# A change to a kernel

A Trainium2 kernel in Tile for eight cores. Each change is traced through the code before it is run; then its result is given, and at the end why.

## The inputs

From the reference program:

~~~python
D_MODEL = 1024
BATCH = 1
SEQ = 1024
DEPTH = 1
N_NSA_HEADS = 8
N_KV_HEADS = 2
GQA_GROUP = N_NSA_HEADS // N_KV_HEADS
HEAD_DIM = 64
NSA_WIDTH = N_NSA_HEADS * HEAD_DIM
KV_WIDTH = N_KV_HEADS * HEAD_DIM
N_BRANCHES = 3
N_GATES = N_BRANCHES * N_NSA_HEADS
CMP_BLOCK = 32
CMP_STRIDE = 16
CMP_HIDDEN = 4 * HEAD_DIM
SLC_BLOCK = 64
SLC_TOPK = 16
N_LOCAL_BLOCKS = 2
WINDOW = 512
Q_BLOCK = 128
GMLP_WIDTH = D_MODEL - NSA_WIDTH
N_GMLP_GROUPS = 8
GMLP_GROUP_DIM = GMLP_WIDTH // N_GMLP_GROUPS
GMLP_CHUNK = 128
IN_WIDTH = NSA_WIDTH + 6 * KV_WIDTH + N_GATES + 2 * GMLP_WIDTH
D_FF = ((8 * D_MODEL + 3 * 256 - 1) // (3 * 256)) * 256
N_BUCKETS = 32
REL_MAX_DISTANCE = 128
RMS_EPS = 1e-6
LN_EPS = 1e-5
kernel_name = "nsa_gmlp_parallel_hybrid"
gather_blocks = jax.vmap(jax.vmap(lambda blocks, ix: blocks[ix]))
_drawn_inputs = setup_float32
def setup_float32(seed: int = 0) -> dict:
    key = jax.random.key(0)
    ks = jax.random.split(key, 20)
    f32 = jnp.float32
    L = DEPTH
    def nrm(k, shape, scale):
        return jax.random.normal(k, shape, f32) * scale
    def gain(k, shape):
        return 1.0 + 0.05 * jax.random.normal(k, shape, f32)
    return {
        "x": nrm(ks[0], (BATCH, SEQ, D_MODEL), 1.0),
        "rel_bias": nrm(ks[1], (N_BUCKETS, N_NSA_HEADS), 0.5),
        "norm_mix_pre": gain(ks[2], (L, D_MODEL)),
        "norm_mix_post": gain(ks[3], (L, D_MODEL)),
        "norm_ffn_pre": gain(ks[4], (L, D_MODEL)),
        "norm_ffn_post": gain(ks[5], (L, D_MODEL)),
        "w_in": nrm(ks[6], (L, D_MODEL, IN_WIDTH), D_MODEL ** -0.5),
        "cmp_pos_k": nrm(ks[7], (L, CMP_BLOCK, HEAD_DIM), 0.1),
        "cmp_w1_k": nrm(ks[8], (L, CMP_BLOCK * HEAD_DIM, CMP_HIDDEN), (CMP_BLOCK * HEAD_DIM) ** -0.5),
        "cmp_w2_k": nrm(ks[9], (L, CMP_HIDDEN, HEAD_DIM), CMP_HIDDEN ** -0.5),
        "cmp_pos_v": nrm(ks[10], (L, CMP_BLOCK, HEAD_DIM), 0.1),
        "cmp_w1_v": nrm(ks[11], (L, CMP_BLOCK * HEAD_DIM, CMP_HIDDEN), (CMP_BLOCK * HEAD_DIM) ** -0.5),
        "cmp_w2_v": nrm(ks[12], (L, CMP_HIDDEN, HEAD_DIM), CMP_HIDDEN ** -0.5),
        "gmlp_ln_g": gain(ks[13], (L, GMLP_WIDTH)),
        "gmlp_ln_b": nrm(ks[14], (L, GMLP_WIDTH), 0.02),
        "gmlp_w_s": nrm(ks[15], (L, N_GMLP_GROUPS, GMLP_CHUNK, GMLP_CHUNK), GMLP_CHUNK ** -0.5),
        "gmlp_b_s": gain(ks[16], (L, N_GMLP_GROUPS, GMLP_CHUNK)),
        "w_out": nrm(ks[17], (L, D_MODEL, D_MODEL), D_MODEL ** -0.5),
        "w_gate_up": nrm(ks[18], (L, D_MODEL, 2 * D_FF), D_MODEL ** -0.5),
        "w_down": nrm(ks[19], (L, D_FF, D_MODEL), D_FF ** -0.5),
    }
def setup_float32(seed=0):
    import zlib
    import numpy as np
    out = dict(_drawn_inputs(seed))
    spreads = {}
    factors = {'cmp_pos_k': 8.0, 'gmlp_ln_b': 6.888}
    for name, (base, spread) in spreads.items():
        noise = np.random.default_rng([zlib.crc32(name.encode()), seed]).standard_normal(out[name].shape)
        drawn = base * np.exp(spread * noise) if base else spread * noise
        out[name] = jnp.asarray(drawn.astype(out[name].dtype))
    for name, factor in factors.items():
        out[name] = (out[name] * factor).astype(out[name].dtype)
    return out
def setup_inputs():
    return {k: jnp.asarray(v).astype(jnp.bfloat16) for k, v in setup_float32(0).items()}
~~~

## The kernel

This version passes the check below.

~~~python
import math
import numpy as np
import ml_dtypes
import concourse.bass as bass
from concourse import mybir
ACT = mybir.ActivationFunctionType
OP = mybir.AluOpType
AX = mybir.AxisListType
BF = mybir.dt.bfloat16
F32 = mybir.dt.float32
PSUM = bass.MemoryType.PSUM
DRAM = bass.MemoryType.DRAM
ALL = [list(range(8))]
NEG = -1e30
def input_shard_spec():
    return {
        "x": (None, ("core_a", "core_b", "hbm"), None),
        "rel_bias": (None, ("core_a", "core_b", "hbm")),
    }
def _bucket(d):
    n = np.maximum(d, 0)
    nf = np.maximum(n, 16).astype(np.float32)
    large = 16 + (np.log(nf / np.float32(16)) / np.float32(math.log(8.0)) * np.float32(16)).astype(np.int32)
    return np.where(n < 16, n, np.minimum(large, 31))
def _consts():
    eye = np.eye(128, dtype=np.float32)
    anti63 = np.zeros((128, 64), np.float32)
    for p in range(63):
        anti63[p, 62 - p] = 1
    oh = np.zeros((128, 128), np.float32)
    b = _bucket(np.arange(128))
    for n in range(128):
        oh[b[n], n] += 1
        oh[31, n] -= 1
    oh[32] = 1
    ohr = oh[:, ::-1]
    misc = np.concatenate([eye, eye[:, ::-1], anti63, oh, ohr], 1).astype(ml_dtypes.bfloat16)
    e8 = np.zeros((8, 512), np.float32)
    for g in range(8):
        e8[g, g * 64:(g + 1) * 64] = 1
    return misc, e8.astype(ml_dtypes.bfloat16)
def kernel(tc, ins, outs):
    nc = tc.nc
    out = outs[0]
    V, S, G, T, SY = nc.vector, nc.scalar, nc.gpsimd, nc.tensor, nc.sync
    x_d = ins["x"][0]
    w_in = ins["w_in"][0]
    c_misc, c_e8 = _consts()
    misc_d = nc.inline_tensor(c_misc, "c_misc")
    e8_d = nc.inline_tensor(c_e8, "c_e8")
    with tc.sbuf_pool(name="sb", bufs=1) as P, tc.psum_pool(name="ps", bufs=2) as Q, \
            tc.tile_pool(name="dr", bufs=1, space=DRAM) as D, tc.manual_schedule():
        def sb(name, shape, dt=BF, **kw):
            return P.tile(shape, dt, name=name, **kw)
        def psA(dt=F32):
            return Q.tile([128, 1024], F32, name="psA", tag="A", bufs=2)
        def psB(shape=(128, 512), dt=F32, tag="B"):
            return Q.tile(list(shape), dt, name="ps" + tag, tag=tag, bufs=2)
        def mm(o, l, r, start=True, stop=True):
            return T.matmul(o, l, r, start=start, stop=stop)
        def load(dst, src, after=None, eng=SY):
            d = eng.dma_start(dst, src)
            if after is not None:
                tc.add_manual_dep(d.ins, after.ins.name,
                                  mybir.DependencyInfo(mybir.DependencyClass.Sync, mybir.DependencyReason.DATA),
                                  reason="bulk load behind an exchange")
            return d
        xt = sb("xt", [128, 1024])
        load(xt[:], x_d)
        misc = sb("misc", [128, 576])
        load(misc[:], misc_d[:], eng=S)
        nc.scalar.preload_act_table(ACT.Exp)
        ident, anti, anti63 = misc[:, 0:128], misc[:, 128:256], misc[0:63, 256:319]
        oh, ohr = misc[0:33, 320:448], misc[0:33, 448:576]
        tab = sb("tab", [32, 1])
        gp = sb("gp", [16, 128])
        load(gp[0:8, :], ins["norm_mix_pre"][0].rearrange("(k p) -> k p", p=128))
        load(gp[8:16, :], ins["norm_ffn_pre"][0].rearrange("(k p) -> k p", p=128))
        load(tab[:], ins["rel_bias"][:, :], eng=S)
        wA = sb("wA", [128, 8, 1304], tag="wA")
        wB = sb("wB", [128, 8, 1024], tag="wB")
        w_in3 = w_in.rearrange("(k p) c -> p k c", p=128)
        load(wA[:, :, 0:512], w_in3[:, :, 0:512])
        load(wA[:, :, 768:1304], w_in3[:, :, 768:1304])
        load(wA[:, :, 512:768], w_in3[:, :, 512:768])
        load(wB[:, :, 512:1024], w_in3[:, :, 1816:2328])
        warm = sb("warm", [128, 128])
        V.memset(warm[:], 0.0)
        mhalf = sb("mhalf", [128, 1], F32)
        G.memset(mhalf[:], -0.5)
        tl = sb("tl", [33, 20])
        G.memset(tl[:], 0.0)
        G.memset(tl[32:33, 0:8], NEG)
        G.memset(tl[32:33, 19:20], NEG)
        edge = sb("edge", [128, 128])
        G.memset(edge[:], 0.0)
        G.affine_select(out=edge[:], in_=edge[:], pattern=[[-1, 128]], compare_op=OP.is_gt, fill=NEG, base=0,
                        channel_multiplier=1)
        def spin(n, ps):
            for _ in range(n):
                mm(ps[:, 0:512].rearrange("p (a b) -> p a b", a=4), warm[:], warm[:].unsqueeze(1).to_broadcast([128, 4, 128]))
        wps = psB(tag="V")
        spin(7, wps)
        junk = sb("junk", [128, 1024], tag="junk")
        ss = sb("ss", [128, 2], F32)
        S.activation(junk[:, 0:512], xt[:, 0:512], ACT.Square, accum_out=ss[:, 0:1])
        V.scalar_tensor_tensor(junk[:, 512:1024], xt[:, 512:1024], 1.0, xt[:, 512:1024], OP.mult, OP.mult,
                               accum_out=ss[:, 1:2])
        rs = sb("rs", [128, 1], F32)
        def rstd(dst, s2, eps=1e-6):
            V.scalar_tensor_tensor(dst, s2[:, 0:1], 1024 * eps, s2[:, 1:2], OP.add, OP.add)
            G.tensor_tensor(dst, dst, mhalf[:], OP.pow)
        rstd(rs[:], ss)
        pg = psB((128, 16), BF)
        T.transpose(pg[:], gp[:], ident[0:16, 0:16])
        g8 = sb("g8", [128, 16], F32)
        V.tensor_scalar(g8[:], pg[:], 32.0, None, OP.mult)
        xs = sb("xs", [128, 1024], tag="xs")
        V.tensor_scalar(xs[:], xt[:], rs[:], None, OP.mult)
        spin(3, wps)
        v2 = sb("v2", [128, 8, 134], tag="v2")
        G.memset(v2[:, :, 64:65], 1.0)
        G.memset(v2[:, :, 129:134], 1.0)
        vc = sb("vc", [63, 65])
        G.memset(vc[:, 64:65], 1.0)
        xT = sb("xT", [128, 8, 128], tag="xT")
        def transp(dst, src, gains):
            for h in range(2):
                pt = psB((128, 4, 128), BF, tag="BV"[h])
                for k in range(4):
                    T.transpose(pt[:, k, :], src[:, (h * 4 + k) * 128:(h * 4 + k + 1) * 128], ident)
                if h == 0:
                    V.tensor_tensor(dst[:, 0:4], pt[:], gains[:, 0:4].unsqueeze(2).to_broadcast([128, 4, 128]), OP.mult)
                else:
                    for k in range(4):
                        S.mul(dst[:, 4 + k, :], pt[:, k, :], gains[:, 4 + k:5 + k])
        transp(xT, xs, g8[:, 0:8])
        V.tensor_copy(tl[0:32, 8:9], tab[:])
        V.tensor_copy(tl[0:32, 18:19], tab[:])
        pw = psB(tag="B")
        mm(pw[0:16, 0:128], tl[:, 0:16], oh)
        mm(pw[32:36, 0:128], tl[:, 16:20], ohr)
        wfs = sb("wfs", [36, 128])
        V.tensor_copy(wfs[0:16], pw[0:16, 0:128])
        V.tensor_copy(wfs[32:36], pw[32:36, 0:128])
        wf = D.tile([16, 128], BF, name="wf")
        wr = D.tile([4, 128], BF, name="wr")
        SY.dma_start(wr[:], wfs[32:36])
        SY.dma_start(wf[:], wfs[0:16])
        hk = sb("hk", [128, 2, 128])
        SY.dma_start(hk[:, 0, :], bass.AP(wr.tensor, 256, [[1, 128], [1, 128]]))
        SY.dma_start(hk[:, 1, :], bass.AP(wr.tensor, 128, [[1, 128], [1, 128]]))
        cb = sb("cb", [63, 1024])
        SY.dma_start(cb[:], bass.AP(wf.tensor, 1, [[16, 63], [1, 1024]]))
        posr = sb("posr", [32, 128])
        load(posr[:, 0:64], ins["cmp_pos_k"][0], eng=S)
        load(posr[:, 64:128], ins["cmp_pos_v"][0], eng=S)
        bs = sb("bs", [8, 128])
        load(bs[:], ins["gmlp_b_s"][0], eng=S)
        e8 = sb("e8", [8, 512])
        load(e8[:], e8_d[:], eng=S)
        tq = sb("tq", [128, 8, 128], tag="h1a")
        tk = sb("tk", [128, 8, 128], tag="h1b")
        t2 = sb("t2", [128, 2, 8, 128], tag="t2")
        recQ = sb("recQ", [128, 2, 8, 128])
        recK = sb("recK", [128, 8, 128])
        c2 = sb("c2", [128, 2, 1040])
        rv = sb("rv", [128, 8, 134])
        lo, hi = slice(0, 64), slice(64, 128)
        V.memset(recQ[hi, 0], 0.0)
        V.memset(recQ[lo, 1], 0.0)
        spin(2, wps)
        pq = psA()[:].rearrange("p (t h f) -> p t h f", t=2, h=4)
        for t in range(4):
            for k in range(8):
                mm(pq[:, t // 2, t % 2, :], wA[:, k, t * 128:(t + 1) * 128], xT[:, k, :], k == 0, k == 7)
        tq4 = tq[:].rearrange("p (t e) f -> p t e f", e=2)
        for t in range(2):
            for e, src in enumerate((lo, hi)):
                for dst in (lo, hi):
                    if t == 0:
                        V.tensor_scalar(tq4[dst, 0:2, e, :], pq[src, t, 0:2, :], 0.125, None, OP.mult)
                    else:
                        S.mul(tq4[dst, 2:4, e, :], pq[src, t, 0:2, :], 0.125)
        pk = psB((128, 2, 128), tag="V")
        for t, c in enumerate((768, 1024)):
            for k in range(8):
                mm(pk[:, t, :], wA[:, k, c:c + 128], xT[:, k, :], k == 0, k == 7)
        ck = sb("ck", [128, 2, 128])
        V.tensor_copy(ck[:], pk[:])
        for t, dst in enumerate((lo, hi)):
            for g, src in enumerate((lo, hi)):
                V.tensor_copy(tk[dst, g * 4:g * 4 + 4, :], ck[src, t, :].unsqueeze(1).to_broadcast([64, 4, 128]))
        with tc.collective(replica_groups=ALL, shared_outs=[recQ[:], recK[:], c2[:], rv[:]], sems=3) as cc:
            n0 = 0
            for br, rows in enumerate((lo, hi)):
                n0 += cc.remote_dma_broadcast_einops(recQ[rows, br], tq[rows], remote_sem=cc.sems[0],
                                                     rearrange="R p S f -> S p R f")
            n0 += cc.remote_dma_broadcast_einops(recK[:], tk[:], remote_sem=cc.sems[0], rearrange="R p S f -> S p R f")
            pc = psB((128, 2, 128))
            for t, c in enumerate((512, 640)):
                for k in range(8):
                    mm(pc[:, t, :], wA[:, k, c:c + 128], xT[:, k, :], k == 0, k == 7)
            cv = sb("cv", [128, 2, 128])
            V.tensor_copy(cv[:], pc[:])
            for dst in (lo, hi):
                for g, src in enumerate((lo, hi)):
                    V.tensor_copy(t2[dst, :, g * 4:g * 4 + 4, :], cv[src].unsqueeze(2).to_broadcast([64, 2, 4, 128]))
            pv = psB((128, 2, 256), tag="V")
            for k in range(8):
                mm(pv[:, 0, 0:128], xT[:, k, :], wA[:, k, 896:1024], k == 0, k == 7)
            for k in range(8):
                mm(pv[:, 0, 128:256], xT[:, k, :], wA[:, k, 1152:1280], k == 0, k == 7)
            for k in range(8):
                mm(pv[:, 1, 0:24], xT[:, k, :], wA[:, k, 1280:1304], k == 0, k == 7)
            gt = sb("gt", [128, 24], F32)
            S.activation(gt[:], pv[:, 1, 0:24], ACT.Tanh, scale=0.5)
            for b in range(2):
                dst = v2[:, :, b * 65:b * 65 + 64].rearrange("p (g r) d -> p g r d", g=2)
                src = pv[:, 0, b * 128:(b + 1) * 128].rearrange("p (g d) -> p g d", g=2)
                for g in range(2):
                    S.copy(dst[:, g], src[:, g, :].unsqueeze(1).to_broadcast([128, 4, 64]))
            V.tensor_scalar(v2[:, :, 130:133], gt[:].rearrange("p (h b) -> p h b", b=3), 0.5, 0.5, OP.mult, OP.add)
            n1 = 0
            for half, off in ((lo, 16), (hi, 0)):
                for kv in range(2):
                    n1 += cc.remote_dma_broadcast_einops(
                        c2[half, kv, off:off + 1024].rearrange("p (r f) -> p r f", r=8), t2[half, kv],
                        remote_sem=cc.sems[1], rearrange="R p S f -> S p R f")
            n2 = cc.remote_dma_broadcast_einops(rv[:], v2[:], remote_sem=cc.sems[2], rearrange="R p S f -> S p R f")
            trig_c = cc.last_trigger
            cc.wait_inc(cc.sems[0], n0, acquire=[recQ[:], recK[:]])
            cc.wait_inc(cc.sems[1], n1, acquire=[c2[:]])
            cc.wait_inc(cc.sems[2], n2, acquire=[rv[:]])
        load(wB[:, :, 0:512], w_in3[:, :, 1304:1816], trig_c)
        lng = sb("lng", [128, 2, 512], tag="lng")
        load(lng[:, 0, :], ins["gmlp_ln_g"][0:1, :].partition_broadcast(128), trig_c)
        load(lng[:, 1, :], ins["gmlp_ln_b"][0:1, :].partition_broadcast(128), trig_c)
        w1 = {}
        w2 = {}
        for n in "kv":
            w1[n] = sb("w1" + n, [128, 16, 256], tag="w1" + n)
            src = ins["cmp_w1_" + n][0].rearrange("(b p d) h -> b d p h", b=2, p=16)
            for b in range(2):
                load(w1[n][b * 64:(b + 1) * 64], src[b], trig_c)
            w2[n] = sb("w2" + n, [128, 2, 64])
            load(w2[n][:], ins["cmp_w2_" + n][0].rearrange("(t p) d -> p t d", p=128), trig_c)
        wsr = sb("wsr", [128, 8, 128], tag="wsr")
        load(wsr[:], ins["gmlp_w_s"][0].rearrange("g t s -> t g s"), trig_c)
        wo = sb("wo", [128, 8, 1024], tag="wo")
        load(wo[:], ins["w_out"][0].rearrange("(k p) c -> p k c", p=128), trig_c)
        gpost = sb("gpost", [128, 2, 1024])
        load(gpost[:, 0, :], ins["norm_mix_post"][0:1, :].partition_broadcast(128), trig_c)
        load(gpost[:, 1, :], ins["norm_ffn_post"][0:1, :].partition_broadcast(128), trig_c)
        wgu = ins["w_gate_up"][0].rearrange("(k p) c -> p k c", p=128)
        FW = [512] * 5 + [256]
        wg, wu = [], []
        def load_gu(c, after):
            w = FW[c]
            wt = sb(f"wgu{c}", [128, 2, 8, w], tag=("wgu0", "wgu1", "wgu2", "wgu3", "wB", "w1v")[c])
            load(wt[:, 0], wgu[:, :, c * 512:c * 512 + w], after)
            load(wt[:, 1], wgu[:, :, 2816 + c * 512:2816 + c * 512 + w], after)
            wg.append(wt[:, 0])
            wu.append(wt[:, 1])
        for c in range(3):
            load_gu(c, trig_c)
        pp = psB((64, 64), BF)
        T.transpose(pp[:, 0:32], posr[:, 0:64], ident[0:32, 0:32])
        T.transpose(pp[:, 32:64], posr[:, 64:128], ident[0:32, 0:32])
        pos = sb("pos", [64, 2, 32])
        V.tensor_copy(pos[:], pp[:].rearrange("p (k f) -> p k f", k=2))
        zu = sb("zu", [128, 512], tag="ob1")
        zv = sb("zv", [128, 512], tag="ob0")
        gx = {}
        def gproj_a(c):
            pu = psB(tag="V")
            for k in range(8):
                mm(pu[:], xT[:, k, :], wB[:, k, c - 1304:c - 792], k == 0, k == 7)
            xu = sb(f"xu{c}", [128, 512], tag=f"sg{c > 1304}")
            sq = sb(f"xq{c}", [128, 512], F32, tag="xs")
            S.copy(xu[:], pu[:])
            S.activation(sq[:], pu[:], ACT.Square)
            G.tensor_scalar(sq[:], sq[:], 0.044715, 1.0, OP.mult, OP.add)
            G.tensor_tensor(sq[:], sq[:], xu[:], OP.mult)
            gx[c] = xu, sq
        def gproj_b(c):
            xu, sq = gx[c]
            S.activation(sq[:], sq[:], ACT.Tanh, scale=math.sqrt(2 / math.pi))
            if c == 1304:
                V.scalar_tensor_tensor(zu[:], sq[:], 1.0, xu[:], OP.add, OP.mult)
                return
            V.scalar_tensor_tensor(sq[:], sq[:], 1.0, xu[:], OP.add, OP.mult)
            bst = sb("bst", [128, 6], F32)
            mv = sb("mv", [128, 2], F32)
            lr = sb("lr", [128, 1], F32)
            V.bn_stats(bst[:], sq[:])
            V.bn_aggr(mv[:], bst[:])
            V.tensor_scalar(lr[:], mv[:, 1:2], 4e-5, None, OP.add)
            G.tensor_tensor(lr[:], lr[:], mhalf[:], OP.pow)
            zn = sb("zn", [128, 512], tag="zn")
            V.tensor_scalar(zn[:], sq[:], mv[:, 0:1], lr[:], OP.subtract, OP.mult)
            G.tensor_tensor(zn[:], zn[:], lng[:, 0, :], OP.mult)
            G.tensor_tensor(zv[:], zn[:], lng[:, 1, :], OP.add)
        wsT = sb("wsT", [128, 8, 128])
        mixed = sb("mixed", [128, 1024], tag="h1b")
        mT = sb("mT", [128, 8, 128])
        def spatial_a():
            G.affine_select(out=wsr[:], in_=wsr[:], pattern=[[0, 8], [-1, 128]], compare_op=OP.is_ge, fill=0.0, base=0,
                            channel_multiplier=1)
        def spatial_a2():
            pws = psB((128, 8, 128), BF)
            for g in range(8):
                T.transpose(pws[:, g, :], wsr[:, g, :], ident)
            S.copy(wsT[:], pws[:])
        def spatial_b():
            psv = psB(tag="V")
            for g in range(8):
                sl = slice(g * 64, (g + 1) * 64)
                mm(psv[:, sl], wsT[:, g, :], zv[:, sl], True, False)
                mm(psv[:, sl], bs[:], e8[:, sl], False, True)
            V.scalar_tensor_tensor(mixed[:, 512:1024], psv[:], 0.5, zu[:], OP.mult, OP.mult)
        def spatial_c():
            pm = psB((128, 4, 128), BF, tag="V")
            for k in range(4):
                T.transpose(pm[:, k, :], mixed[:, 512 + k * 128:512 + (k + 1) * 128], ident)
            S.copy(mT[:, 4:8, :], pm[:])
        negm = sb("negm", [128, 3, 8], F32)
        kc = sb("kc", [64, 64])
        osw = sb("osw", [128, 8, 64], F32, tag="lng")
        oc = sb("oc", [128, 8, 64], F32, tag="wsr")
        oall = sb("oall", [128, 8, 64])
        units = [(br, i) for i in (7, 6, 1, 0, 5, 4, 3, 2) for br in range(2)]
        P_, PT_, A_ = {}, {}, {}
        def count(u):
            br, i = u
            return i + 1 if br == 0 else min(i, 4) + 1
        def logits(u):
            br, i = u
            cnt = count(u)
            A = psA()
            near = min(2, cnt)
            def qk(n, start, stop):
                mm(A[:, n * 128:(n + 1) * 128], recQ[:, br, i, :], recK[:, i - n, :], start, stop)
            for n in range(2, cnt):
                cut = br == 1 and n == 4
                qk(n, True, not cut)
            if br == 1 and cnt == 5:
                mm(A[:, 512:640], edge[:], ident, False, True)
            mm(A[:, 0:near * 128], anti, hk[:, 0:near, :].rearrange("p n f -> p (n f)"), True, False)
            for n in range(near):
                qk(n, False, n == near - 1)
            A_[u] = A
        def rowmax(u):
            br, i = u
            V.tensor_reduce(negm[:, br, i:i + 1], A_[u][:, 0:count(u) * 128], AX.X, OP.max, negate=True)
        def expo(u):
            br, i = u
            cnt = count(u)
            P_[u] = sb(f"P{br}", [128, (8, 5)[br], 128], tag=f"P{br}", bufs=2)
            S.activation(P_[u][:, 0:cnt, :], A_[u][:, 0:cnt * 128].rearrange("p (n f) -> p n f", f=128), ACT.Exp,
                         bias=negm[:, br, i:i + 1])
        def flip(u):
            br, i = u
            cnt = count(u)
            tp = psB((128, 8, 128), BF)
            for n in range(cnt):
                T.transpose(tp[:, n, :], P_[u][:, n, :], ident)
            PT_[u] = sb(f"PT{br}", [128, (8, 5)[br], 128], tag=f"PT{br}", bufs=2)
            (S.copy if br == 0 else V.tensor_copy)(PT_[u][:, 0:cnt, :], tp[:, 0:cnt, :])
        av = {}
        def avs(u):
            br, i = u
            if i % 2 and br == 0:
                av[0] = psB((128, 2, 2, 65), tag="V")
            a = av[0]
            cnt = count(u)
            for n in range(cnt):
                mm(a[:, i % 2, br, :], PT_[u][:, n, :], rv[:, i - n, br * 65:br * 65 + 65], n == 0, n == cnt - 1)
            if i % 2 == 0 and br == 1:
                den = sb("den", [128, 2, 2], F32, tag="den", bufs=2)
                V.tensor_scalar(den[:], a[:, :, :, 64], 1e-30, None, OP.max)
                V.reciprocal(den[:], den[:])
                V.tensor_tensor(den[:], den[:], rv[:, i:i + 2, 131:133], OP.mult)
                o = sb("ob", [128, 2, 2, 64], F32, tag="ob", bufs=2)
                V.tensor_tensor(o[:], a[:, :, :, 0:64], den[:].unsqueeze(3).to_broadcast([128, 2, 2, 64]), OP.mult)
                G.tensor_tensor(osw[:, i:i + 2, :], o[:, :, 0, :], o[:, :, 1, :], OP.add)
                if i == 2:
                    for j in (4, 2):
                        G.tensor_tensor(oall[:, j:j + 2, :], osw[:, j:j + 2, :], oc[:, j:j + 2, :], OP.add)
        cx = {}
        def comp_a():
            V.tensor_copy(c2[lo, :, 1024:1040], pos[:, :, 0:16])
            V.tensor_copy(c2[hi, :, 1024:1040], pos[:, :, 16:32])
        def comp_b(kv):
            if kv == 0:
                cx["hp"] = psB((128, 4, 64), tag="V")
            n = "kv"[kv]
            blk = c2[:, kv, 16:1040].rearrange("p (c f) -> p c f", f=16)
            for t in range(2):
                for p in range(16):
                    mm(cx["hp"][:, kv * 2 + t, :], w1[n][:, p, t * 128:(t + 1) * 128], blk[:, :, p], p == 0, p == 15)
        def comp_c():
            hp = cx["hp"]
            hb = sb("hb", [128, 4, 63], F32, tag="junk")
            bias = sb("hbias", [128, 4], F32)
            V.tensor_copy(bias[:], hp[:, :, 63])
            V.tensor_tensor(hb[:], hp[:, :, 0:63], bias[:].unsqueeze(2).to_broadcast([128, 4, 63]), OP.add)
            sq = sb("sq", [128, 4, 63], F32, tag="zn")
            G.tensor_tensor(sq[:], hb[:], hb[:], OP.mult)
            G.tensor_scalar(sq[:], sq[:], 0.044715, 1.0, OP.mult, OP.add)
            G.tensor_tensor(sq[:], sq[:], hb[:], OP.mult)
            cx["hb"], cx["sq"] = hb, sq
        def comp_d():
            hb, sq = cx["hb"], cx["sq"]
            S.activation(sq[:], sq[:], ACT.Tanh, scale=math.sqrt(2 / math.pi))
            hg = sb("hg", [128, 4, 63])
            V.scalar_tensor_tensor(hg[:], sq[:], 1.0, hb[:], OP.add, OP.mult)
            pc = psB((64, 2, 64), tag="V")
            for t in range(2):
                mm(pc[:, 0, 0:63], w2["k"][:, t, :], hg[:, t, :], t == 0, t == 1)
            for t in range(2):
                mm(pc[0:63, 1, :], hg[:, 2 + t, :], w2["v"][:, t, :], t == 0, t == 1)
            V.tensor_scalar(kc[:, 0:63], pc[:, 0, 0:63], 0.5, None, OP.mult)
            V.tensor_scalar(vc[:, 0:64], pc[0:63, 1, :], 0.5, None, OP.mult)
        def cb_a():
            Ac = psB((128, 8, 64), tag="V")
            for i in range(8):
                mm(Ac[:, i, 0:63], recQ[lo, 0, i, :], kc[:, 0:63], True, False)
                mm(Ac[:, i, 0:63], cb[:, i * 128:(i + 1) * 128], anti63, False, True)
            V.tensor_reduce(negm[:, 2, :], Ac[:, :, 0:63], AX.X, OP.max, negate=True)
            V.memset(negm[0:31, 2, 0:1], 0.0)
            lc = sb("lc", [128, 8, 63], F32, tag="junk")
            V.tensor_tensor(lc[:], Ac[:, :, 0:63], negm[:, 2, :].unsqueeze(2).to_broadcast([128, 8, 63]), OP.add)
            cx["Pc"] = sb("Pc", [128, 8, 63], tag="zn")
            S.activation(cx["Pc"][:], lc[:], ACT.Exp)
        def cb_b():
            tp = psB((128, 8, 128), BF)
            for i in range(8):
                T.transpose(tp[0:63, i, :], cx["Pc"][:, i, :], ident)
            cx["PTc"] = sb("PTc", [63, 8, 128], tag="xs")
            S.copy(cx["PTc"][:], tp[0:63])
        def cb_c():
            for g in range(2):
                a = psB((128, 4, 65), tag="V")
                for n in range(4):
                    mm(a[:, n, :], cx["PTc"][:, g * 4 + n, :], vc[:])
                den = sb("denc", [128, 4], F32, tag="denc", bufs=2)
                V.tensor_scalar(den[:], a[:, :, 64], 1e-30, None, OP.max)
                V.reciprocal(den[:], den[:])
                V.tensor_tensor(den[:], den[:], rv[:, g * 4:g * 4 + 4, 130], OP.mult)
                V.tensor_tensor(oc[:, g * 4:g * 4 + 4], a[:, :, 0:64], den[:].unsqueeze(2).to_broadcast([128, 4, 64]),
                                OP.mult)
        def cb_d():
            G.tensor_tensor(oall[:, 6:8, :], osw[:, 6:8, :], oc[:, 6:8, :], OP.add)
            G.tensor_tensor(oall[:, 0:2, :], osw[:, 0:2, :], oc[:, 0:2, :], OP.add)
        fill = {0: [lambda: gproj_a(1816)], 2: [lambda: gproj_b(1816)], 4: [lambda: gproj_a(1304)],
                6: [lambda: gproj_b(1304), comp_a], 7: [lambda: comp_b(0)], 8: [lambda: comp_b(1), comp_c],
                10: [comp_d, spatial_a], 11: [cb_a], 12: [spatial_a2], 13: [cb_b], 14: [cb_c, cb_d], 15: [spatial_b],
                16: [spatial_c]}
        for n in range(len(units) + 3):
            if n < len(units):
                logits(units[n])
                rowmax(units[n])
            if 0 <= n - 2 < len(units):
                flip(units[n - 2])
            if n < len(units):
                expo(units[n])
            if 0 <= n - 3 < len(units):
                avs(units[n - 3])
            for f in fill.get(n, ()):
                f()
        mx3 = mixed[:, 0:512].rearrange("p (r d) -> p r d", r=8)
        with tc.collective(replica_groups=ALL, shared_outs=[mixed[:]], sems=1) as cc:
            (s0,) = cc.sems
            n0 = cc.remote_dma_broadcast_einops(mx3, oall[:], remote_sem=s0, rearrange="R p S f -> S p R f")
            trig_o = cc.last_trigger
            cc.wait_inc(s0, n0, acquire=[mixed[:, 0:512]])
        G.tensor_scalar(gpost[:], gpost[:], 32.0, None, OP.mult)
        for c in range(3, 6):
            load_gu(c, trig_o)
        po = psA()
        def oproj(ks, last):
            for n in range(2):
                for k in ks:
                    mm(po[:, n * 512:(n + 1) * 512], mT[:, k, :], wo[:, k, n * 512:(n + 1) * 512],
                       k == 4, last and k == ks[-1])
        oproj((4, 5, 6, 7), False)
        wps = psB(tag="V")
        spin(4, wps)
        pm = psB((128, 4, 128), BF, tag="V")
        for k in range(4):
            T.transpose(pm[:, k, :], mixed[:, k * 128:(k + 1) * 128], ident)
        S.copy(mT[:, 0:4, :], pm[:])
        oproj((0, 1, 2, 3), True)
        junk = sb("junk2", [128, 1024], tag="junk")
        H = (slice(0, 512), slice(512, 1024))
        def sumsq(src, dst, h):
            S.activation(junk[:, H[h]], src[:, H[h]], ACT.Square, accum_out=dst[:, h:h + 1])
        def postnorm(ps, gain, resid, dst, name, between):
            ssn = sb("ss" + name, [128, 2], F32)
            sumsq(ps, ssn, 0)
            sumsq(ps, ssn, 1)
            rn = sb("rs" + name, [128, 1], F32)
            rstd(rn[:], ssn)
            tmp = sb("tmp" + name, [128, 1024], tag="t2")
            S.mul(tmp[:, H[1]], ps[:, H[1]], rn[:])
            V.scalar_tensor_tensor(tmp[:, H[0]], ps[:, H[0]], rn[:], gain[:, H[0]], OP.mult, OP.mult)
            V.tensor_tensor(dst[:, H[0]], tmp[:, H[0]], resid[:, H[0]], OP.add)
            between(0)
            V.tensor_tensor(tmp[:, H[1]], tmp[:, H[1]], gain[:, H[1]], OP.mult)
            V.tensor_tensor(dst[:, H[1]], tmp[:, H[1]], resid[:, H[1]], OP.add)
            between(1)
        h1 = sb("h1", [128, 1024], tag="h1a")
        ss3 = sb("ss3", [128, 2], F32)
        postnorm(po, gpost[:, 0, :], xt, h1, "2", lambda h: sumsq(h1, ss3, h))
        spin(8, wps2 := psB(tag="V"))
        rs3 = sb("rs3", [128, 1], F32)
        rstd(rs3[:], ss3)
        nc.scalar.preload_act_table(ACT.Silu)
        hs = sb("hs", [128, 1024], tag="xs")
        for h in range(2):
            V.tensor_scalar(hs[:, H[h]], h1[:, H[h]], rs3[:], None, OP.mult)
        hT = sb("hT", [128, 8, 128], tag="xT")
        transp(hT, hs, g8[:, 8:16])
        spin(2, wps2)
        wdt = [sb("wd0", [128, 10, 1024], tag="wA"), sb("wd1", [128, 4, 1024], tag="w1k"),
               sb("wd2", [128, 8, 1024], tag="wo")]
        def wd(t):
            return wdt[0][:, t] if t < 10 else wdt[1][:, t - 10] if t < 14 else wdt[2][:, t - 14]
        for t0, t1_ in ((0, 4), (4, 10), (10, 14), (14, 18), (18, 22)):
            n = 0 if t0 < 10 else 1 if t0 < 14 else 2
            o = (0, 10, 14)[n]
            load(wdt[n][:, t0 - o:t1_ - o],
                 ins["w_down"][0, t0 * 128:t1_ * 128, :].rearrange("(t p) d -> p t d", p=128), trig_o)
        aTs = [sb(f"aT{n}", [128, 8, 128], tag=("P0", "P0", "PT0")[n], bufs=2) for n in range(3)]
        pd = psA()
        for c in range(6):
            nt = 4 if c < 5 else 2
            w = nt * 128
            pg_, pu_ = psB(), psB(tag="V")
            for ps_, ww in ((pg_, wg[c]), (pu_, wu[c])):
                for t in range(nt):
                    for k in range(8):
                        mm(ps_[:, t * 128:(t + 1) * 128], ww[:, k, t * 128:(t + 1) * 128], hT[:, k, :], k == 0, k == 7)
            sg = sb("sg", [128, 512], tag=f"sg{c % 2}")
            S.activation(sg[:, 0:w], pg_[:, 0:w], ACT.Silu)
            V.tensor_tensor(aTs[c // 2][:, c % 2 * 4:c % 2 * 4 + nt, :].rearrange("p t f -> p (t f)"), sg[:, 0:w], pu_[:, 0:w], OP.mult)
        for n in range(2):
            for t in range(22):
                mm(pd[:, n * 512:(n + 1) * 512], aTs[t // 8][:, t % 8, :], wd(t)[:, n * 512:(n + 1) * 512], t == 0, t == 21)
        yo = sb("yo", [128, 1024], tag="wsr")
        postnorm(pd, gpost[:, 1, :], h1, yo, "4", lambda h: None)
        ya = sb("ya", [128, 8, 1024], tag="wgu0")
        with tc.collective(replica_groups=ALL, shared_outs=[ya[:]], sems=1) as cc:
            (s0,) = cc.sems
            n0 = cc.remote_dma_broadcast_einops(ya[:], yo[:], remote_sem=s0, repeat="R p f -> S p R f")
            cc.wait_inc(s0, n0, acquire=[ya[:]])
        SY.dma_start(out[0].rearrange("(r p) f -> p r f", p=128), ya[:])
~~~

## The check

Each version is built for the chip and then run in the instruction-level simulator with its race detector on. The run must end, and the outputs must be finite and agree with the reference within bounds. A version can fail by a data race, a semaphore race, a deadlock, NaN or inf, wrong values, a read of memory that it has not written, or a refusal by the build. The simulator fills memory that was never written with NaN and refuses most reads of bytes that still belong to an earlier tile. Tile gives a tile its slot at its first write; tiles of one tag take their slots in the order in which the code first writes them, while other ready work may be reordered; a deadlock over slots is found when the kernel is built.

## Change 1, to the kernel above

~~~diff
--- before.py
+++ after.py
@@ -80,10 +80,10 @@
         wA = sb("wA", [128, 8, 1304], tag="wA")
         wB = sb("wB", [128, 8, 1024], tag="wB")
         w_in3 = w_in.rearrange("(k p) c -> p k c", p=128)
+        load(wA[:, :, 768:1152], w_in3[:, :, 768:1152])
         load(wA[:, :, 0:512], w_in3[:, :, 0:512])
-        load(wA[:, :, 768:1304], w_in3[:, :, 768:1304])
         load(wA[:, :, 512:768], w_in3[:, :, 512:768])
-        load(wB[:, :, 512:1024], w_in3[:, :, 1816:2328])
+        load(wA[:, :, 1152:1304], w_in3[:, :, 1152:1304])
         warm = sb("warm", [128, 128])
         V.memset(warm[:], 0.0)
         mhalf = sb("mhalf", [128, 1], F32)
@@ -170,18 +170,6 @@
         V.memset(recQ[hi, 0], 0.0)
         V.memset(recQ[lo, 1], 0.0)
         spin(2, wps)
-        pq = psA()[:].rearrange("p (t h f) -> p t h f", t=2, h=4)
-        for t in range(4):
-            for k in range(8):
-                mm(pq[:, t // 2, t % 2, :], wA[:, k, t * 128:(t + 1) * 128], xT[:, k, :], k == 0, k == 7)
-        tq4 = tq[:].rearrange("p (t e) f -> p t e f", e=2)
-        for t in range(2):
-            for e, src in enumerate((lo, hi)):
-                for dst in (lo, hi):
-                    if t == 0:
-                        V.tensor_scalar(tq4[dst, 0:2, e, :], pq[src, t, 0:2, :], 0.125, None, OP.mult)
-                    else:
-                        S.mul(tq4[dst, 2:4, e, :], pq[src, t, 0:2, :], 0.125)
         pk = psB((128, 2, 128), tag="V")
         for t, c in enumerate((768, 1024)):
             for k in range(8):
@@ -191,12 +179,25 @@
         for t, dst in enumerate((lo, hi)):
             for g, src in enumerate((lo, hi)):
                 V.tensor_copy(tk[dst, g * 4:g * 4 + 4, :], ck[src, t, :].unsqueeze(1).to_broadcast([64, 4, 128]))
+        tq4 = tq[:].rearrange("p (t e) f -> p t e f", e=2)
+        for t in range(2):
+            pq = psA()[:, 0:256].rearrange("p (h f) -> p h f", h=2)
+            for h in range(2):
+                for k in range(8):
+                    c = (t * 2 + h) * 128
+                    mm(pq[:, h, :], wA[:, k, c:c + 128], xT[:, k, :], k == 0, k == 7)
+            for e, src in enumerate((lo, hi)):
+                for dst in (lo, hi):
+                    o = tq4[dst, t * 2:t * 2 + 2, e, :]
+                    if t:
+                        S.mul(o, pq[src], 0.125)
+                    else:
+                        V.tensor_scalar(o, pq[src], 0.125, None, OP.mult)
         with tc.collective(replica_groups=ALL, shared_outs=[recQ[:], recK[:], c2[:], rv[:]], sems=3) as cc:
-            n0 = 0
+            n0 = cc.remote_dma_broadcast_einops(recK[:], tk[:], remote_sem=cc.sems[0], rearrange="R p S f -> S p R f")
             for br, rows in enumerate((lo, hi)):
                 n0 += cc.remote_dma_broadcast_einops(recQ[rows, br], tq[rows], remote_sem=cc.sems[0],
                                                      rearrange="R p S f -> S p R f")
-            n0 += cc.remote_dma_broadcast_einops(recK[:], tk[:], remote_sem=cc.sems[0], rearrange="R p S f -> S p R f")
             pc = psB((128, 2, 128))
             for t, c in enumerate((512, 640)):
                 for k in range(8):
@@ -232,6 +233,7 @@
             cc.wait_inc(cc.sems[0], n0, acquire=[recQ[:], recK[:]])
             cc.wait_inc(cc.sems[1], n1, acquire=[c2[:]])
             cc.wait_inc(cc.sems[2], n2, acquire=[rv[:]])
+        load(wB[:, :, 512:1024], w_in3[:, :, 1816:2328], trig_c)
         load(wB[:, :, 0:512], w_in3[:, :, 1304:1816], trig_c)
         lng = sb("lng", [128, 2, 512], tag="lng")
         load(lng[:, 0, :], ins["gmlp_ln_g"][0:1, :].partition_broadcast(128), trig_c)
@@ -277,15 +279,16 @@
             for k in range(8):
                 mm(pu[:], xT[:, k, :], wB[:, k, c - 1304:c - 792], k == 0, k == 7)
             xu = sb(f"xu{c}", [128, 512], tag=f"sg{c > 1304}")
-            sq = sb(f"xq{c}", [128, 512], F32, tag="xs")
+            sq = sb(f"xq{c}", [128, 512], F32, tag="junk" if c == 1304 else "xs")
             S.copy(xu[:], pu[:])
             S.activation(sq[:], pu[:], ACT.Square)
             G.tensor_scalar(sq[:], sq[:], 0.044715, 1.0, OP.mult, OP.add)
             G.tensor_tensor(sq[:], sq[:], xu[:], OP.mult)
             gx[c] = xu, sq
         def gproj_b(c):
+            S.activation(gx[c][1][:], gx[c][1][:], ACT.Tanh, scale=math.sqrt(2 / math.pi))
+        def gproj_c(c):
             xu, sq = gx[c]
-            S.activation(sq[:], sq[:], ACT.Tanh, scale=math.sqrt(2 / math.pi))
             if c == 1304:
                 V.scalar_tensor_tensor(zu[:], sq[:], 1.0, xu[:], OP.add, OP.mult)
                 return
@@ -295,8 +298,12 @@
             lr = sb("lr", [128, 1], F32)
             V.bn_stats(bst[:], sq[:])
             V.bn_aggr(mv[:], bst[:])
-            V.tensor_scalar(lr[:], mv[:, 1:2], 4e-5, None, OP.add)
+            G.tensor_scalar(lr[:], mv[:, 1:2], 4e-5, None, OP.add)
             G.tensor_tensor(lr[:], lr[:], mhalf[:], OP.pow)
+            gx["ln"] = mv, lr
+        def gproj_d():
+            mv, lr = gx["ln"]
+            sq = gx[1816][1]
             zn = sb("zn", [128, 512], tag="zn")
             V.tensor_scalar(zn[:], sq[:], mv[:, 0:1], lr[:], OP.subtract, OP.mult)
             G.tensor_tensor(zn[:], zn[:], lng[:, 0, :], OP.mult)
@@ -413,6 +420,8 @@
         def comp_d():
             hb, sq = cx["hb"], cx["sq"]
             S.activation(sq[:], sq[:], ACT.Tanh, scale=math.sqrt(2 / math.pi))
+        def comp_e():
+            hb, sq = cx["hb"], cx["sq"]
             hg = sb("hg", [128, 4, 63])
             V.scalar_tensor_tensor(hg[:], sq[:], 1.0, hb[:], OP.add, OP.mult)
             pc = psB((64, 2, 64), tag="V")
@@ -453,10 +462,10 @@
         def cb_d():
             G.tensor_tensor(oall[:, 6:8, :], osw[:, 6:8, :], oc[:, 6:8, :], OP.add)
             G.tensor_tensor(oall[:, 0:2, :], osw[:, 0:2, :], oc[:, 0:2, :], OP.add)
-        fill = {0: [lambda: gproj_a(1816)], 2: [lambda: gproj_b(1816)], 4: [lambda: gproj_a(1304)],
-                6: [lambda: gproj_b(1304), comp_a], 7: [lambda: comp_b(0)], 8: [lambda: comp_b(1), comp_c],
-                10: [comp_d, spatial_a], 11: [cb_a], 12: [spatial_a2], 13: [cb_b], 14: [cb_c, cb_d], 15: [spatial_b],
-                16: [spatial_c]}
+        fill = {3: [lambda: gproj_a(1816)], 5: [lambda: gproj_b(1816), lambda: gproj_a(1304)],
+                6: [lambda: gproj_c(1816)], 7: [lambda: gproj_b(1304), comp_a], 8: [lambda: gproj_c(1304), gproj_d],
+                9: [lambda: comp_b(0)], 10: [lambda: comp_b(1), comp_c], 12: [comp_d, spatial_a], 13: [comp_e],
+                14: [cb_a], 15: [cb_b, spatial_a2], 16: [cb_c, cb_d, spatial_b], 17: [spatial_c]}
         for n in range(len(units) + 3):
             if n < len(units):
                 logits(units[n])
@@ -478,12 +487,11 @@
         G.tensor_scalar(gpost[:], gpost[:], 32.0, None, OP.mult)
         for c in range(3, 6):
             load_gu(c, trig_o)
-        po = psA()
+        po = [psA(), psA()]
         def oproj(ks, last):
             for n in range(2):
                 for k in ks:
-                    mm(po[:, n * 512:(n + 1) * 512], mT[:, k, :], wo[:, k, n * 512:(n + 1) * 512],
-                       k == 4, last and k == ks[-1])
+                    mm(po[n][:, 0:512], mT[:, k, :], wo[:, k, n * 512:(n + 1) * 512], k == 4, last and k == ks[-1])
         oproj((4, 5, 6, 7), False)
         wps = psB(tag="V")
         spin(4, wps)
@@ -495,31 +503,31 @@
         junk = sb("junk2", [128, 1024], tag="junk")
         H = (slice(0, 512), slice(512, 1024))
         def sumsq(src, dst, h):
-            S.activation(junk[:, H[h]], src[:, H[h]], ACT.Square, accum_out=dst[:, h:h + 1])
+            S.activation(junk[:, H[h]], src, ACT.Square, accum_out=dst[:, h:h + 1])
         def postnorm(ps, gain, resid, dst, name, between):
             ssn = sb("ss" + name, [128, 2], F32)
-            sumsq(ps, ssn, 0)
-            sumsq(ps, ssn, 1)
+            sumsq(ps[0][:, 0:512], ssn, 0)
+            sumsq(ps[1][:, 0:512], ssn, 1)
             rn = sb("rs" + name, [128, 1], F32)
             rstd(rn[:], ssn)
-            tmp = sb("tmp" + name, [128, 1024], tag="t2")
-            S.mul(tmp[:, H[1]], ps[:, H[1]], rn[:])
-            V.scalar_tensor_tensor(tmp[:, H[0]], ps[:, H[0]], rn[:], gain[:, H[0]], OP.mult, OP.mult)
-            V.tensor_tensor(dst[:, H[0]], tmp[:, H[0]], resid[:, H[0]], OP.add)
+            tmp = [sb(f"tmp{name}{h}", [128, 512], tag=("t2", "zn")[h]) for h in range(2)]
+            S.mul(tmp[1][:], ps[1][:, 0:512], rn[:])
+            V.scalar_tensor_tensor(tmp[0][:], ps[0][:, 0:512], rn[:], gain[:, H[0]], OP.mult, OP.mult)
+            V.tensor_tensor(dst[0][:], tmp[0][:], resid[0], OP.add)
             between(0)
-            V.tensor_tensor(tmp[:, H[1]], tmp[:, H[1]], gain[:, H[1]], OP.mult)
-            V.tensor_tensor(dst[:, H[1]], tmp[:, H[1]], resid[:, H[1]], OP.add)
+            V.tensor_tensor(tmp[1][:], tmp[1][:], gain[:, H[1]], OP.mult)
+            V.tensor_tensor(dst[1][:], tmp[1][:], resid[1], OP.add)
             between(1)
-        h1 = sb("h1", [128, 1024], tag="h1a")
+        h1 = [sb("h1_0", [128, 512], tag="h1a"), sb("h1_1", [128, 512], tag="ob1")]
         ss3 = sb("ss3", [128, 2], F32)
-        postnorm(po, gpost[:, 0, :], xt, h1, "2", lambda h: sumsq(h1, ss3, h))
+        postnorm(po, gpost[:, 0, :], [xt[:, h] for h in H], h1, "2", lambda h: sumsq(h1[h][:], ss3, h))
         spin(8, wps2 := psB(tag="V"))
         rs3 = sb("rs3", [128, 1], F32)
         rstd(rs3[:], ss3)
         nc.scalar.preload_act_table(ACT.Silu)
         hs = sb("hs", [128, 1024], tag="xs")
         for h in range(2):
-            V.tensor_scalar(hs[:, H[h]], h1[:, H[h]], rs3[:], None, OP.mult)
+            V.tensor_scalar(hs[:, H[h]], h1[h][:], rs3[:], None, OP.mult)
         hT = sb("hT", [128, 8, 128], tag="xT")
         transp(hT, hs, g8[:, 8:16])
         spin(2, wps2)
@@ -533,7 +541,7 @@
             load(wdt[n][:, t0 - o:t1_ - o],
                  ins["w_down"][0, t0 * 128:t1_ * 128, :].rearrange("(t p) d -> p t d", p=128), trig_o)
         aTs = [sb(f"aT{n}", [128, 8, 128], tag=("P0", "P0", "PT0")[n], bufs=2) for n in range(3)]
-        pd = psA()
+        pd = [psA(), psA()]
         for c in range(6):
             nt = 4 if c < 5 else 2
             w = nt * 128
@@ -547,12 +555,14 @@
             V.tensor_tensor(aTs[c // 2][:, c % 2 * 4:c % 2 * 4 + nt, :].rearrange("p t f -> p (t f)"), sg[:, 0:w], pu_[:, 0:w], OP.mult)
         for n in range(2):
             for t in range(22):
-                mm(pd[:, n * 512:(n + 1) * 512], aTs[t // 8][:, t % 8, :], wd(t)[:, n * 512:(n + 1) * 512], t == 0, t == 21)
-        yo = sb("yo", [128, 1024], tag="wsr")
-        postnorm(pd, gpost[:, 1, :], h1, yo, "4", lambda h: None)
+                mm(pd[n][:, 0:512], aTs[t // 8][:, t % 8, :], wd(t)[:, n * 512:(n + 1) * 512], t == 0, t == 21)
+        yo = [sb("yo0", [128, 512], tag="ob0"), sb("yo1", [128, 512], tag="xs")]
+        postnorm(pd, gpost[:, 1, :], [t[:] for t in h1], yo, "4", lambda h: None)
         ya = sb("ya", [128, 8, 1024], tag="wgu0")
-        with tc.collective(replica_groups=ALL, shared_outs=[ya[:]], sems=1) as cc:
-            (s0,) = cc.sems
-            n0 = cc.remote_dma_broadcast_einops(ya[:], yo[:], remote_sem=s0, repeat="R p f -> S p R f")
-            cc.wait_inc(s0, n0, acquire=[ya[:]])
-        SY.dma_start(out[0].rearrange("(r p) f -> p r f", p=128), ya[:])
+        with tc.collective(replica_groups=ALL, shared_outs=[ya[:]], sems=2) as cc:
+            n0 = [cc.remote_dma_broadcast_einops(ya[:, :, H[h]], yo[h][:], remote_sem=cc.sems[h], repeat="R p f -> S p R f")
+                  for h in range(2)]
+            for h in range(2):
+                cc.wait_inc(cc.sems[h], n0[h], acquire=[ya[:, :, H[h]]])
+        for h in range(2):
+            SY.dma_start(out[0].rearrange("(r p) f -> p r f", p=128)[:, :, H[h]], ya[:, :, H[h]])
~~~

### Trace

1. The hunks in order.
 - Loads: `wA` columns 768:1152 come first, then 0:512, 512:768 and 1152:1304. The `wB` 512:1024 load moves behind `trig_c`.
 - Q/K projection: K is now ahead of Q. Q uses two `psA()` tiles, 256 columns each. The `recK` broadcast comes first on `cc.sems[0]`.
 - gMLP: `xq1304` moves to tag `junk`. `gproj_b` is split into b, c and d, and the `lr` add goes from V to G.
 - `comp_d` is split into d and e, and the whole `fill` table is renumbered.
 - `po` and `pd` become two `psA()` tiles each. `tmp`, `h1` and `yo` become pairs on tags `t2`/`zn`, `h1a`/`ob1` and `ob0`/`xs`.
 - The last collective takes two semaphores, one per half of `ya`, and two stores.

2. Does every `wA` column still get written before use? 768:1152, 0:512, 512:768 and 1152:1304 cover 0:1304 with no gap. Q reads 0:512, K reads 768:896 and 1024:1152, `pc` reads 512:768, `pv` reads 896:1024 and 1152:1304. For `wB`, `gproj_a(1816)` reads columns 512:1024 and `gproj_a(1304)` reads 0:512. Both loads are still written ahead of those reads in the code, so Tile has the dependence. Closed.

3. Q projection. For t=0, `c` is 0 then 128; for t=1, 256 then 384. That matches the former `t * 128` with `t // 2, t % 2`. `pq` is [128, 2, 128] fp32, 1 KiB, in one bank. The h=1 group's start clears the bits of that bank, but h=0 has finished its eight matmuls by then, and the Trainium skill (PSUM) says that only bits are cleared, not data. `o = tq4[dst, t*2:t*2+2, e, :]` is [64, 2, 128], as is `pq[src]`. V and S may both read PSUM. The two tiles use both slots of tag `A`, which are freed by the scalings ahead of the logits. Closed.

4. First collective. `n0` sums the same three broadcasts in another order, and the one wait on `cc.sems[0]` takes the full sum. No partial wait exists. Closed.

5. Tag `junk`, one slot: early `junk`, `xq1304` (n=5), `hb` (n=10), `lc` (n=14), `junk2`. `xq1304` is last read by `gproj_c(1304)` at n=8. `hb` is last read by `comp_e` at n=13, before `lc`. Sizes are 2048, 2048, 1008, 2016 and 2048 bytes. Closed.

6. Tag `xs`: `xs`, `xq1816` (n=3, last read by `gproj_d` at n=8), `PTc` (n=15, read n=16), `hs`, `yo1`. Tag `zn`: `zn` (n=8, read there), `sq` (n=10, read n=13), `Pc` (n=14, read n=15), `tmp21`, `tmp41`. Tag `ob1`: `zu` (n=8, read n=16), then `h1_1`. Tag `ob0`: `zv` (n=8, read n=16), then `yo0`. Each holder is finished before the next first write.

7. Tag `wsr`: `wsr` is last read by `spatial_a2` at n=15, and `oc` is first written by `cb_c` at n=16. The late read of `oc` is in `avs` of the last unit, index 15, at n=18. `cb_d` at n=16 reads `osw[:, 6:8]` and `osw[:, 0:2]`. Closed.

8. Tag `lng`: `osw = sb("osw", [128, 8, 64], F32, tag="lng")` shares the single slot with `lng` (pool `bufs=1`). Is `lng` finished before `osw` is first written? `units` begins (0,7), (1,7), (0,6), (1,6), so (1,6) has index 3. `avs` runs at `n - 3`, hence at n=6. There i=6 is even and br=1, so it runs `G.tensor_tensor(osw[:, i:i + 2, :], o[:, :, 0, :], o[:, :, 1, :], OP.add)`. That is the first write of `osw`.

9. The readers of `lng` are now in `gproj_d`: `G.tensor_tensor(zn[:], zn[:], lng[:, 0, :], OP.mult)` and `G.tensor_tensor(zv[:], zn[:], lng[:, 1, :], OP.add)`. The new `fill` puts them at 8: `8: [lambda: gproj_c(1304), gproj_d]`. Formerly they sat in `gproj_b(1816)` at n=2, four trips ahead of the `osw` write. They now come two trips after it.

10. Follow the slot. The `osw` write at n=6 needs the slot, which frees only after the last reader of `lng`, the `zv` add at n=8. Both are on G, and the body is traced inside `tc.manual_schedule()`, so the written order on G holds the `osw` add ahead of the `lng` reads. The Trainium skill (PSUM) calls the GpSimdE queue strict FIFO. The add at n=6 waits for a release that stands behind it on its own queue, a cycle on every run.

11. Could other ready work move ahead and break the cycle? The `lng` readers depend on `sq`, `mv`, `lr` and `zn`, none of which reads `osw`, so data alone does not close the cycle; the order on G does. Only a reordering of G under the manual schedule would open it. Every other tag of the passing code finishes a holder before the first write that needs its slot, so no printed line relies on such a reordering.

12. PSUM tag `V`, two slots: `av[0]` lives over n=3–6, 7–10, 11–14 and 15–18. Beside it stand single short holders: `pu` (3, 5), `hp` (9–10), `pc` (13), `Ac` (14), `a`, `a`, `psv` (16), `pm` (17). One slot remains for each. Closed.

13. `po[n][:, 0:512]` and `pd[n][:, 0:512]` are one bank each, started at k=4 and t=0. `pd` takes the `A` slots after the first `postnorm` has read `po`. `G.tensor_scalar(lr[:], mv[:, 1:2], ...)` has only SBUF operands, legal on GpSimd.

14. Last collective: half h of `ya` has its own semaphore and its own wait; each store reads the acquired half. Shapes [128, 8, 512] agree. No fault.

15. Forecast: the one fault is the slot shared by `lng` and `osw`, whose new holder is written on G at n=6 while the old one is read on G at n=8. It does not depend on timing, and it is met when slots are assigned, before any value is computed. A deadlock over slots is expected. The remaining doubt is whether the manual schedule lets G reorder.

Verdict before the run: it deadlocks (chance of passing: 7 in 100).

### Result

The version deadlocked.

~~~text
concourse.bass_interp.DeadlockException: Deadlock detected!
Tile osw_390 (needed by I-565, InstTensorTensor from kernel.py::393) is waiting for a slot of tag 'lng' of pool 'sb' (bufs=1); all of that tag's slots are held by lng_349.
If the tiles on a line above must be live at the same time, raise bufs= for their tag or give some of them another tag.
Core 0, ins I-572, InstTensorScalarPtr from kernel.py::301 deadlocked waiting for instruction I-565, InstTensorTensor from kernel.py::393 to start in instruction I-572
Core 0, ins I-573, InstTensorTensor from kernel.py::302 deadlocked waiting for instruction I-572, InstTensorScalarPtr from kernel.py::301 to complete in instruction I-573
Core 0, ins I-610, InstTensorScalarPtr from kernel.py::308 deadlocked waiting for instruction I-573, InstTensorTensor from kernel.py::302 to complete in instruction I-610
Core 0, ins I-611, InstTensorTensor from kernel.py::309 deadlocked waiting for instruction I-610, InstTensorScalarPtr from kernel.py::308 to complete in instruction I-611
Core 0, ins I-611, InstTensorTensor from kernel.py::309 deadlocked waiting for instruction I-573, InstTensorTensor from kernel.py::302 to start in instruction I-611
Core 0, ins I-612, InstTensorTensor from kernel.py::310 deadlocked waiting for instruction I-611, InstTensorTensor from kernel.py::309 to complete in instruction I-612
Core 0, ins I-621, InstTensorReduce from kernel.py::362 deadlocked waiting for instruction I-610, InstTensorScalarPtr from kernel.py::308 to start in instruction I-621
Core 0, ins I-625, InstTensorCopy from kernel.py::376 deadlocked waiting for instruction I-621, InstTensorReduce from kernel.py::362 to start in instruction I-625
Core 0, ins I-627, InstActivation from kernel.py::367 deadlocked waiting for instruction I-621, InstTensorReduce from kernel.py::362 to complete in instruction I-627
Core 0, ins I-669, InstTensorReduce from kernels/tile_own_9d33
~~~

## Trying a fix

Steps 8 to 10 found this: I-565, the `osw` add, waits for tag `lng`, held by `lng_349`, whose readers follow at n=8. The pasted message is cut. `osw` needs 2048 bytes free from n=6 to n=18; tag `h1a` fits between `tq` and `h1_0`, adding no space.

~~~diff
--- before.py
+++ after.py
@@ -334,5 +334,5 @@
         negm = sb("negm", [128, 3, 8], F32)
         kc = sb("kc", [64, 64])
-        osw = sb("osw", [128, 8, 64], F32, tag="lng")
+        osw = sb("osw", [128, 8, 64], F32, tag="h1a")
         oc = sb("oc", [128, 8, 64], F32, tag="wsr")
         oall = sb("oall", [128, 8, 64])
~~~

The `osw` add at n=6 now waits only for the scalings and sends that use `tq`, all written before the loop, and `h1_0` is written after the last `osw` read at n=18. All three fit 2048 bytes, so SBUF does not grow. The other slots that the trace recounted show no conflict. What remains is a fault hidden behind the deadlock, in the split accumulators or the last collective's two halves. Chance of passing: 88 in 100.

The patched version passed the check.

The run confirms that tag `h1a` carries `tq`, `osw` and `h1_0` without a deadlock and that no second fault stood behind the first; the patched version was not run on a chip. The patch cures the fault and gives up no part of change 1. The forecast's "now waits only for the scalings and sends that use `tq`" is too narrow: the add also reads `o`. Tag `t2`, free between the sends and the first `postnorm`, is another candidate, which no run tested.

## Why change 1 failed

The rule comes from the code and the message: with `bufs=1` a tag has one slot, and the last reads of the slot's holder must not wait for the next tile's first write, whether through the order of one engine or through a chain over several engines, as I-610 on V is part of here. Before the change, both `lng` reads sat in `gproj_b(1816)` at n=2, four trips ahead of the `osw` write at n=6, so the slot was free in time.

On a chip. The build stops while the instructions are being ordered, so no program exists and nothing reaches a chip.

The trace in hindsight. Steps 8 to 10 hold and decided it. Step 10 reaches the cycle through the two `lng` operations on G alone; the message shows the chain to those operations already held behind I-565 two trips earlier, at the `lr` add I-572, which change 1 itself moved to G, and running on through the `pow` I-573 and the `zn` write I-610. The open doubt of steps 11 and 15, whether the manual schedule lets G move other work ahead, is settled by the message: I-572 waits for I-565 to start. The trace named no second fault, and the patched version, which changes the tag of `osw` alone, passed.

To carry over. When a change delays work in a manually scheduled kernel, list, for each tag, the last reads and writes of a slot's holder and the first writer of the tile that must take the slot. Check that none of those reads and writes waits for that writer, by queue order or by data, on the same engine or through others.
